# A change to a kernel

A Trainium2 kernel in raw Bass. Each change is traced through the code before it is run; then its result is given, and at the end why.

## The inputs

From the reference program:

~~~python
D_MODEL = 1024
BATCH = 1
SEQ = 512
DEPTH = 1
GRID_W = 64
CTX_LEN = 256
N_Q_HEADS = 8
N_KV_HEADS = 2
HEAD_DIM = 64
GROUP = N_Q_HEADS // N_KV_HEADS
ATTN_DIM = N_Q_HEADS * HEAD_DIM
KV_DIM = N_KV_HEADS * HEAD_DIM
CONV_DIM = D_MODEL - ATTN_DIM
MIX_DIM = ATTN_DIM + CONV_DIM
CONV_K = 3
OFF_K = ATTN_DIM
OFF_V = OFF_K + KV_DIM
OFF_B = OFF_V + KV_DIM
OFF_C = OFF_B + CONV_DIM
OFF_U = OFF_C + CONV_DIM
MIX_IN_DIM = OFF_U + CONV_DIM
D_FF = 2816
N_MOD = 9
ROPE_THETA = 10000.0
Q_BLOCK = 128
ATTN_SCALE = HEAD_DIM ** -0.5
EPS = 1e-6
CHUNK = 64
N_META = 16
DN_HEADS = 8
DN_DK = 128
DN_DV = 256
DN_CONV = 4
DN_QK = DN_HEADS * DN_DK
DN_V = DN_HEADS * DN_DV
SB_HEADS = 8
SB_DH = 128
SB_W = SB_HEADS * SB_DH
SB_BLOCK = 128
D_FF_2 = -(-8 * D_MODEL // (3 * 256)) * 256
PROJ_WIDTH = 2 * DN_QK + 2 * DN_V + 2 * DN_HEADS + 3 * SB_W + 2 * D_MODEL
RMS_EPS = 1e-6
L2_EPS = 1e-6
_drawn_inputs = setup_inputs
def setup_inputs(seed=0):
    out = dict(first_inputs(seed))
    for name, value in second_inputs(seed + 1).items():
        if name != "x":
            out[name + "_2"] = value
    return out
def setup_inputs(seed=0):
    import zlib
    import numpy as np
    out = dict(_drawn_inputs(seed))
    spreads = {}
    factors = {'norm_ffn1': 5.793,
     'q_norm': 8.0,
     'k_norm': 8.0,
     'attn_out_norm': 4.316,
     'conv_out_norm': 4.358,
     'norm_ffn2': 6.478,
     'norm_mix_gain_2': 4.062,
     'dn_out_norm_gain_2': 8.0,
     'sb_q_norm_gain_2': 27.492,
     'sb_k_norm_gain_2': 26.957,
     'norm_ffn_gain_2': 12.953}
    for name, (base, spread) in spreads.items():
        noise = np.random.default_rng([zlib.crc32(name.encode()), seed]).standard_normal(out[name].shape)
        drawn = base * np.exp(spread * noise) if base else spread * noise
        out[name] = __import__('jax').numpy.asarray(drawn.astype(out[name].dtype))
    for name, factor in factors.items():
        out[name] = (out[name] * factor).astype(out[name].dtype)
    return out
~~~

## The kernel

This version passes the check below. Parts that the changes do not touch are left out, as marked.

~~~python
from contextlib import ExitStack
import concourse.bass as bass
from concourse import mybir
BASE = 16512
TOP = 229344
P = 128
F32 = mybir.dt.float32
F32R = mybir.dt.float32r
ALU = mybir.AluOpType
ACT = mybir.ActivationFunctionType
AX = mybir.AxisListType
D = 1024
KT = 8
TX = 512
TC = 256
T1 = TX + TC
T2 = 528
NH = 8
FF = 22
FF_PARTS = [(0, 8), (8, 7), (15, 7)]
CH = 128
EPS = 1e-6
SMALL = {}
# ... lines 24 to 30 left out
NSMALL = _at
CONST = {}
# ... lines 33 to 37 left out
NCONST = _at
# ... lines 39 to 42 left out
    def ada(j):
        plan.extend(("w_ada", 8 * j + i, 8, False) for i in range(8))
    def ffn(n):
        for p, (f0, nf) in enumerate(FF_PARTS):
            for f in range(f0, f0 + nf):
                plan.append((f"w_in{n}", f, 8, True))
                plan.append((f"w_in{n}", FF + f, 8, True))
            plan.extend((f"w_out{n}_{p}", o, nf, True) for o in range(KT))
# ... lines 51 to 82 left out
def width(ap):
    n = 1
    for d in ap.shape[1:]:
        n *= d
    return n
class Queues:
    def __init__(self, nc, ctx):
        self.nc = nc
        self.ctx = ctx
        self.engines = {"pe": nc.tensor, "act": nc.scalar, "dve": nc.vector, "pool": nc.gpsimd, "sp": nc.sync}
        self.queue = {e: [] for e in self.engines}
        self.sem = {e: self.semaphore(f"s_{e}") for e in ("pe", "act", "dve", "pool")}
        self.count = {e: 0 for e in self.sem}
        self.seen = {e: {} for e in self.engines}
        self.dma_count = {}
        self.table = None
        self.clock = {e: 0.0 for e in self.engines}
        self.dma_clock = 0.0
        self.done = {}
    def semaphore(self, name):
        return self.ctx.enter_context(self.nc.semaphore(name))
    def wait(self, eng, after):
        for tok in after:
            if tok is None:
                continue
            name, sem, value = tok
            if self.seen[eng].get(name, 0) < value:
                self.seen[eng][name] = value
                self.queue[eng].append(lambda e, sem=sem, value=value: e.wait_ge(sem, value))
    def when(self, after):
        return max((self.done[t[0], t[2]] for t in after if t is not None), default=0.0)
    def do(self, eng, instruction, after=(), mark=True, cost=300.0):
# ... lines 115 to 122 left out
        sem = self.sem[eng]
        self.queue[eng].append(lambda e: instruction(e).then_inc(sem, 1))
        self.done[eng, self.count[eng]] = self.clock[eng]
        return self.last(eng)
    def last(self, eng):
        return (eng, self.sem[eng], self.count[eng])
    def dma(self, eng, out, in_, name_sem, after=()):
        name, sem = name_sem
        self.wait(eng, after)
        self.dma_count[name] = self.dma_count.get(name, 0) + 16
        self.queue[eng].append(lambda e: e.dma_start(out, in_).then_inc(sem, 16))
        self.clock[eng] = max(self.clock[eng], self.when(after)) + 50.0
        self.dma_clock = max(self.dma_clock, self.clock[eng]) + 1500.0
        self.done[name, self.dma_count[name]] = self.dma_clock + 1500.0
        return (name, sem, self.dma_count[name])
    def act(self, out, in_, func, after=(), **kw):
        cost = 0.83 * width(out) + 100.0
        if func in (ACT.Exp, ACT.Ln, ACT.Silu, ACT.Sigmoid) and self.table not in ("exp", func):
            cost += 1300.0
        if func in (ACT.Exp, ACT.Ln) and self.table != "exp":
            self.queue["act"].append(lambda e: e.preload_act_table_set("natural_log_exp_and_others"))
            self.table = "exp"
        elif func in (ACT.Silu, ACT.Sigmoid):
            self.table = func
        return self.do("act", lambda e: e.activation(out, in_, func, **kw), after, cost=cost)
    def copy(self, out, in_, after=()):
        return self.act(out, in_, ACT.Copy, after)
    def tt(self, out, a, b, op, after=(), eng="dve"):
        return self.do(eng, lambda e: e.tensor_tensor(out, a, b, op), after,
                       cost=(2.25 if eng == "pool" else 1.04) * width(out) + 70.0)
    def ts(self, out, a, s1, s2, op0, op1, after=(), eng="dve"):
        if s2 is None:
            return self.do(eng, lambda e: e.tensor_scalar(out, a, s1, None, op0), after,
                           cost=0.7 * width(out) + 70.0)
        return self.do(eng, lambda e: e.tensor_scalar(out, a, s1, s2, op0, op1), after,
                       cost=0.7 * width(out) + 70.0)
    def stt(self, out, a, s, b, op0, op1, after=()):
        return self.do("dve", lambda e: e.scalar_tensor_tensor(out=out, in0=a, scalar=s, in1=b, op0=op0, op1=op1),
                       after, cost=1.04 * width(out) + 70.0)
    def mm(self, out, lhsT, rhs, start, stop, after=(), mark=True):
        fast = lhsT.dtype == F32R
        return self.do("pe", lambda e: e.matmul(out, lhsT, rhs, start=start, stop=stop), after, mark,
                       cost=max(width(out) / 2.4, 107.0) if fast else max(1.68 * width(out), 107.0))
    def tr(self, out, in_, ident, after=(), mark=True):
        return self.do("pe", lambda e: e.transpose(out, in_, ident), after, mark, cost=109.0)
class Mem:
    def __init__(self, nc, at):
        self.nc, self.at = nc, at
    def put(self, name, shape, dt=F32):
        n = 4
        for d in shape[1:]:
            n *= d
        t = self.nc.alloc_sbuf_tensor_at(name, shape, dt, offset=self.at)
        self.at += (n + 31) // 32 * 32
        assert self.at <= TOP, (name, self.at - TOP)
        return t
class Bank:
    def __init__(self, ap):
        self.ap = ap
        self.free = []
        self.taken = None
class Pool:
    def __init__(self, banks, q=None):
        self.banks = banks
        self.n = 0
        self.q = q
    def take(self):
        if self.q is not None:
            b = min((b for b in self.banks if b.free is not b.taken), key=lambda b: self.q.when(b.free))
            b.taken = b.free
            return b
        b = self.banks[self.n % len(self.banks)]
        self.n += 1
        return b
class Weights:
    RAW = 4
    PARTS = 3
    AHEAD = 2
    def __init__(self, q, mem, dram, plan):
        self.q, self.dram, self.plan = q, dram, plan
        sb = lambda name, dt: mem.put(name, [P, 8, P], dt)
        self.raw = [sb(f"w_raw{i}", F32) for i in range(self.RAW)]
        self.hi = [sb(f"w_hi{i}", F32R) for i in range(self.PARTS)]
        self.lo = [sb(f"w_lo{i}", F32R) for i in range(self.PARTS)]
        self.sems = [(f"s_w{i}", q.semaphore(f"s_w{i}")) for i in range(self.RAW)]
        self.loaded = []
        self.raw_free = {}
        self.part_free = []
        self.split = {}
        self.n_split = 0
        self.n_unit = 0
        self.used = 0
        self.now = None
        self.lo_engine = "dve"
        self.pump()
    def pump(self):
        while len(self.loaded) < len(self.plan):
            n = len(self.loaded)
            if n >= self.RAW and n - self.RAW not in self.raw_free:
                break
            name, i, nt, _ = self.plan[n]
            s = n % self.RAW
            self.loaded.append(self.q.dma("sp", self.raw[s][:, 0:nt, :].rearrange("p a b -> p (a b)"),
                                          self.dram[name][i], self.sems[s], self.raw_free.get(n - self.RAW, ())))
    def split_next(self):
        n = self.n_split
        self.n_split += 1
        name, i, nt, parts = self.plan[n]
        if not parts:
            return
        s = n % self.RAW
        m = self.used
        self.used += 1
        r = m % self.PARTS
        free = [self.part_free[m - self.PARTS]] if m >= self.PARTS else []
        raw, hi, lo = self.raw[s][:, 0:nt, :], self.hi[r][:, 0:nt, :], self.lo[r][:, 0:nt, :]
        t_hi = self.q.copy(hi, raw, [self.loaded[n], *free])
        t_lo = self.q.tt(lo, raw, hi.bitcast(F32), ALU.subtract, [self.loaded[n], t_hi, *free], eng=self.lo_engine)
        self.raw_free[n] = (t_hi, t_lo)
        self.split[n] = (hi, lo, [t_hi, t_lo])
        self.pump()
    def next(self, key):
        n = self.n_unit
        self.n_unit += 1
        name, i, nt, parts = self.plan[n]
        assert (name, i) == key, (key, self.plan[n])
        while self.n_split < len(self.plan) and self.n_split <= n + self.AHEAD:
            if self.used - len(self.part_free) >= self.PARTS and self.plan[self.n_split][3]:
                break
            self.split_next()
        self.now = n
        if parts:
            return self.split[n]
        return self.raw[n % self.RAW][:, 0:nt, :], None, [self.loaded[n]]
    def release(self, tok):
        if self.plan[self.now][3]:
            self.part_free.append(tok)
        else:
            self.raw_free[self.now] = (tok,)
            self.pump()
BLOCKED = "blocked"
def weave(q, streams):
    live = [[s, ()] for s in streams]
    def advance(x):
        x[1] = next(x[0], None)
        if x[1] is None:
            live.remove(x)
# ... lines 270 to 277 left out
def drive(main, filler, ratio):
    owed = 0.0
    for _ in main:
        owed += ratio
        while owed >= 1:
            owed -= 1
            if next(filler, "end") == "end":
                owed = -1e9
    for _ in filler:
        pass
def run(steps):
    while True:
        try:
            next(steps)
        except StopIteration as e:
            return e.value
def program(nc, ins, out):
    with ExitStack() as ctx:
        q = Queues(nc, ctx)
        build(q, ins, out)
        block = ctx.enter_context(nc.Block())
        for name, reg in (("pe", block.tensor), ("act", block.scalar), ("dve", block.vector),
                          ("pool", block.gpsimd), ("sp", block.sync)):
            def run(eng, name=name):
                for step in q.queue[name]:
                    step(eng)
            reg(run)
COLS1 = [(0, 512), (512, 256)]
COLSX = [(0, 512)]
COLS2 = [(0, 264), (264, 264)]
def halves(ap, cols):
    if cols == COLS2:
        return ap.rearrange("p (a b) -> p a b", a=2)[:, :, 0:264]
    return ap[:, 0:sum(n for _, n in cols)]
def as_halves(ap, cols):
    return ap.rearrange("p (a b) -> p a b", a=2) if cols == COLS2 else ap
class Ops:
    def __init__(self, q, mem, ins):
        self.q = q
        self.small = mem.put("small", [P, NSMALL])
        self.const = mem.put("const", [P, NCONST])
        self.t_rstd = None
        self.t_small = q.dma("act", self.small[:], ins["small"], ("s_load", q.semaphore("s_load")))
        self.t_const = q.dma("act", self.const[:], ins["const"], ("s_load2", q.semaphore("s_load2")))
    def sm(self, name, i=0, n=1, rows=(0, P)):
        a, _ = SMALL[name]
        return self.small[rows[0]:rows[1], a + i:a + i + n]
    def cs(self, name, r=P, n=P, i=0):
        a, _ = CONST[name]
        return self.const[0:r, a + i * P:a + i * P + n]
    def product_steps(self, key, xh, xl, cols, pool, ready):
        q = self.q
        wh, wl, t_w = self.W.next(key)
        b = pool.take()
        nt = wh.shape[1]
        tok = None
        for k in range(nt):
            after = [*(t_w if k == 0 else ()), *(b.free if k == 0 else ()),
                     ready[k] if isinstance(ready, list) else ready]
            for i, (c0, n) in enumerate(cols):
                for p, (w, x) in enumerate(((wh, xh), (wh, xl), (wl, xh))):
                    end = i == len(cols) - 1 and k == nt - 1 and p == 2
                    tok = q.mm(b.ap[:, i * 512:i * 512 + n], w[:, k, :], x[:, k, c0:c0 + n], k == 0 and p == 0,
                               k == nt - 1 and p == 2, after, mark=end)
                    after = ()
            if k < nt - 1:
                yield ()
        self.W.release(tok)
        return b, tok
    def product(self, *args):
        return run(self.product_steps(*args))
    def parts(self, hi, lo, src, after=(), eng="dve"):
        t = self.q.copy(hi, src, after)
        return self.q.tt(lo, src, hi.bitcast(F32), ALU.subtract, [t, *after], eng=eng)
    def rstd(self, src, scale, eps, v, t, y, after):
        q = self.q
        b = q.act(t, src, ACT.Ln, [*after, self.t_const, self.t_rstd], scale=scale, bias=self.cs("eps", n=1))
        a = q.ts(v, src, scale, eps, ALU.mult, ALU.add, [b])
        c = q.act(y, t, ACT.Exp, [b], scale=-0.5)
        q.stt(t, y, -0.5, v, ALU.mult, ALU.mult, [c])
        q.tt(t, t, y, ALU.mult)
        self.t_rstd = q.stt(y, t, 1.5, y, ALU.add, ALU.mult)
        return a, self.t_rstd
class Stats:
    def __init__(self, o, acc, sq, cols):
        self.o, self.acc, self.sq, self.cols = o, acc, sq, cols
        self.n = 0
        self.free = [None, None]
        self.t = None
    def add(self, src, after):
        q, i = self.o.q, self.n % 2
        if self.n == 0:
            self.t = q.act(self.acc, src, ACT.Square, after)
        else:
            a = q.act(self.sq[i], src, ACT.Square, [*after, self.free[i]])
            self.t = q.tt(self.acc, self.acc, self.sq[i], ALU.add, [a, self.t], eng="pool")
            self.free[i] = self.t
        self.n += 1
    def finish(self, pool, dim, v, t, y, after=()):
        q, cols = self.o.q, self.cols
        b = pool.take()
        for i, (c0, n) in enumerate(cols):
            m = q.mm(b.ap[:, 512 * i:512 * i + n], self.o.cs("ones"), self.acc[:, c0:c0 + n], True, True,
                     [self.t, self.o.t_const, *b.free])
        f, r = self.o.rstd(halves(b.ap, cols), 1.0 / dim, EPS, as_halves(v, cols), as_halves(t, cols),
                           as_halves(y, cols), [m, q.last("dve"), *after])
        b.free = [f]
        return r
def build(q, ins, out):
    nc, ctx = q.nc, q.ctx
    ps = ctx.enter_context(nc.psum_tensor("ps", [P, 8, 512], F32))
    flat = ps[:].rearrange("p a b -> p (a b)")
    mem = Mem(nc, BASE)
    o = Ops(q, mem, ins)
    W = o.W = Weights(q, mem, ins, unit_plan())
    sm, cs = o.sm, o.cs
    def pairs(lo, hi):
        return Pool([Bank(flat[:, i * 1024:(i + 1) * 1024]) for i in range(lo, hi)])
    def singles(lo, hi):
        return Pool([Bank(ps[:, i, :]) for i in range(lo, hi)])
    def load(name, dst, src, after=(), eng="act"):
        return q.dma(eng, dst, src, (name, q.semaphore(name)), after)
    def everyone():
        return [q.last(e) for e in q.sem]
    def barrier(*more):
        toks = everyone() + list(more)
        for eng in q.sem:
            q.wait(eng, toks)
        q.wait("sp", more)
    M = mem.put("M", [P, 9, KT, 2])
    AM = mem.put("AM", [P, 3, KT, 2])
    GM = mem.put("GM", [P, 2, KT, 2])
    sc = mem.put("sc", [P, 16])
    t_sc = q.act(sc[:], sm("c", 0, 16), ACT.Silu, [o.t_small])
    low = mem.at
    high = low + 2 * 4 * TX * 4 + 512
    x_spill = nc.dram_tensor("x_spill", (P, KT, TX), F32).ap()
    h_spill = nc.dram_tensor("h_spill", (P, KT, T2), F32).ap()
    mem = Mem(nc, low)
    mixc = mem.put("mixc", [P, 4, TX])
    att = mem.put("att", [P, 4, TX])
    mem = Mem(nc, high)
    xh = mem.put("x1h", [P, KT, T1], F32R)
    xl = mem.put("x1l", [P, KT, T1], F32R)
    after_xn = mem.at
    X = mem.put("X", [P, KT, T1])
    hh = mem.put("h1h", [P, 8, T1], F32R)
    hl = mem.put("h1l", [P, 8, T1], F32R)
    tm = [mem.put(f"f1_t{i}", [P, T1])[:] for i in range(6)]
    row = mem.put("row", [2, 2, 512])
    def ada(j, pool):
        toks = []
        for u in range(2):
            b = pool.take()
            for v in range(4):
                w, _, t_w = W.next(("w_ada", 8 * j + 4 * u + v))
                w = w.rearrange("p a b -> p (a b)").rearrange("p (a b) -> p a b", a=2)
                for i in range(2):
                    k = 2 * v + i
                    tok = q.mm(b.ap[0:2, 0:512], sc[:, 2 * k:2 * k + 2], w[:, i, :], k == 0, k == KT - 1,
                               [*t_w, *b.free, t_sc], mark=i == 1)
                W.release(tok)
            e = q.copy(row[:, u, :], b.ap[0:2, 0:512], [tok])
            b.free = [e]
            toks.append(e)
        b = pool.take()
        for i in range(8):
            m = q.tr(b.ap[:, 2 * i:2 * i + 2], row[:, i // 4, (i % 4) * P:(i % 4 + 1) * P], cs("ident", 2, 2),
                     [*toks, o.t_const, *b.free], mark=i == 7)
        bias = sm("b_ada", 8 * j, 8).unsqueeze(2).broadcast_to([P, 8, 2])
        b.free = [q.tt(M[:, j, :, :], b.ap[:, 0:16].rearrange("p (a b) -> p a b", b=2), bias, ALU.add, [m])]
    def scales(i, j, gain):
        g = sm(gain, 0, 8).unsqueeze(2).broadcast_to([P, KT, 2])
        return q.stt(AM[:, i, :, :], M[:, j, :, :], 1.0, g, ALU.add, ALU.mult)
    def modulate(X, y, r, groups, A, B, h, l, s):
        out_toks = []
        for k in range(KT):
            t = s[k % len(s)]
            before = [out_toks[k - len(s)]] if k >= len(s) else []
            m = q.tt(t, X[:, k, :], y, ALU.mult, [r, *before], eng="pool" if k % 3 == 2 else "dve")
            for g, (c0, n) in enumerate(groups):
                m = q.ts(t[:, c0:c0 + n], t[:, c0:c0 + n], A(k, g), B(k, g), ALU.mult, ALU.add, [m])
            out_toks.append(o.parts(h[:, k, :], l[:, k, :], t, [m]))
        return out_toks
    def scaled(X, y, r, gain, h, l, s):
        out_toks = []
        for k in range(KT):
            t = s[k % len(s)]
            m = q.stt(t, X[:, k, :], sm(gain, k), y, ALU.mult, ALU.mult, [r, *out_toks[k - len(s):k - len(s) + 1]]
                      if k >= len(s) else [r])
            out_toks.append(o.parts(h[:, k, :], l[:, k, :], t, [m]))
        return out_toks
# ... lines 470 to 501 left out
    GX = [(0, TX)]
    def Af(i):
        return lambda k, g: AM[:, i, k, g:g + 1]
    def Bf(j):
        return lambda k, g: M[:, j, k, g:g + 1]
    def Gf(i):
        return lambda k, g: GM[:, i, k, g:g + 1]
# ... lines 509 to 531 left out
    mem = Mem(nc, after_xn)
    row = mem.put("row2", [2, 2, 512])
    const1 = mem.put("const1", [P, NCONST1])
    t_c1 = load("s_c1", const1[:], ins["const1"], everyone(), "sp")
    def c1(name):
        a, n = CONST1[name]
        return const1[:, a:a + n]
# ... lines 539 to 545 left out
    PT = [mem.put(f"PT{i}", [P, 6, TX]) for i in range(2)]
# ... lines 547 to 552 left out
        raw, v, w, y, sqv = (a[:, 0:T] for a in qkt)
        e = q.copy(raw, halves(b.ap, cols), [tok, q.last("dve"), q.last("pool")])
        b.free = [e]
        a = q.act(sqv, raw, ACT.Square, [e])
        b2 = pool.take()
        for i, (c0, n) in enumerate(cols):
            m = q.mm(b2.ap[:, c0:c0 + n], c1("ones64"), sqv[:, c0:c0 + n], True, True, [a, t_c1, *b2.free])
        f, r = o.rstd(b2.ap[:, 0:T], 1.0 / 64, EPS, v, w, y, [m])
        b2.free = [f]
# ... lines 562 to 568 left out
        b3.free = [x2]
# ... lines 570 to 581 left out
    b.free = [e]
# ... lines 583 to 588 left out
        src = b.ap[:, 0:384].rearrange("p (a b) -> p a b", b=P)
# ... lines 590 to 600 left out
        bb.free = list(all_free)
# ... lines 602 to 680 left out
    mem = Mem(nc, high)
# ... lines 682 to 684 left out
    H = mem.put("H", [P, KT, T2])
    hh = mem.put("h2h", [P, 8, T2], F32R)
    hl = mem.put("h2l", [P, 8, T2], F32R)
    tm = [mem.put(f"f2_t{i}", [P, T2])[:] for i in range(6)]
# ... lines 689 to 691 left out
    XV = H[:, :, 16:T2]
# ... lines 693 to 695 left out
    t = [None] * 8
    for half, (src, gain) in enumerate(((mixc, "conv_out"), (att, "attn_out"))):
        st = Stats(o, (tmx[5], tv[2])[half], [tv[0], tv[1]], COLSX)
        for k in range(4):
            st.add(src[:, k, :], [q.last("dve")])
        r = st.finish(pool, 512, tmx[0], tmx[1], tmx[4], [])
        done = []
        for k in range(4):
            y = (tmx[2], tmx[3])[k % 2]
            m = q.stt(y, src[:, k, :], sm(gain, k), tmx[4], ALU.mult, ALU.mult, [r])
            kk = 4 * (1 - half) + k
            t[kk] = o.parts(mh[:, kk, :], ml[:, kk, :], y, [m])
    st = Stats(o, tmx[5], [tv[0], tv[1]], COLSX)
    for k in range(KT):
        b, tok = o.product(("w_mix_out", k), mh, ml, COLSX, pool, t)
        b.free = [q.stt(XV[:, k, :], b.ap[:, 0:TX], M[:, 5, k, 0:1], XV[:, k, :], ALU.mult, ALU.add,
                        [tok, *t_h])]
        st.add(XV[:, k, :], b.free)
    r = st.finish(pool, D, tmx[0], tmx[1], tmx[4], [q.last("act")])
    t = modulate(XV, tmx[4], r, GX, Af(2), Bf(6), mh, ml, [tmx[0], tmx[1], tmx[2], tmx[3]])
    st = Stats(o, tmx[5], [tv[0], tv[1]], COLSX)
    ffn("2", XV, COLSX, GX, mh, ml, hh[:, :, 0:TX], hl[:, :, 0:TX], Gf(1), pool,
        ([tmx[0], tmx[1]], [tmx[2], tmx[3]]), t, st)
    r = st.finish(pool, D, tmx[0], tmx[1], tmx[4], [q.last("act")])
    st = Stats(o, tm[5], [tm[2], tm[3]], COLS2)
    for k in range(KT):
        m = q.stt(XV[:, k, :], XV[:, k, :], sm("final_norm", k), tmx[4], ALU.mult, ALU.mult, [r])
        st.add(H[:, k, :], [m])
    t_spill = load("s_hsp", h_spill, H[:], everyone(), "sp")
    r = st.finish(pool, D, tm[0], tm[1], tm[4], [q.last("act")])
    t_n = scaled(H, tm[4], r, "norm_mix2", Nh, Nl, [tm[0], tm[1], tm[2], tm[3]])
    barrier(t_spill)
    acc = Mem(nc, low).put("acc", [P, KT, T2])
    pool = pairs(0, 2)
    chain = singles(4, 8)
    chain.q = q
    W.lo_engine = "pool"
    delta_net(o, Mem(nc, after_n), ins, Nh, Nl, t_n, acc, pool, chain)
    barrier()
    stick(o, Mem(nc, after_n), Nh, Nl, acc, pool, chain)
    barrier()
    W.lo_engine = "dve"
    t_h = load("s_hback", H[:], h_spill, [t_spill, *everyone()], "sp")
    pool = pairs(0, 4)
    t = [o.parts(Nh[:, k, :], Nl[:, k, :], acc[:, k, :]) for k in range(KT)]
    st = Stats(o, tm[5], [tm[2], tm[3]], COLS2)
    for k in range(KT):
        b, tok = o.product(("w_o2", k), Nh, Nl, COLS2, pool, t)
        x = as_halves(H[:, k, :], COLS2)
        b.free = [q.tt(x, x, halves(b.ap, COLS2), ALU.add, [tok, t_h])]
        st.add(H[:, k, :], b.free)
    r = st.finish(pool, D, tm[0], tm[1], tm[4], [q.last("act")])
    t = scaled(H, tm[4], r, "norm_ffn_2", Nh, Nl, [tm[0], tm[1], tm[2], tm[3]])
    t = ffn("3", H, COLS2, None, Nh, Nl, hh, hl, None, pool, ([tm[0], tm[1]], [tm[2], tm[3]]), t, None)
    t = load("s_out", out, H[:, :, 16:T2], [t], "sp")
    q.wait("sp", [t])
def delta_net(o, mem, ins, hn_h, hn_l, t_n, acc, pool, chain):
    q, W, sm, cs = o.q, o.W, o.sm, o.cs
    WIDE = [(0, P, 4), (4, 16, 1)]
    GROUPS = [(0, P, 2), (2, P, 2), (4, 16, 1)]
    SIZES = [P] * 4 + [16]
    ha = lambda ap: as_halves(ap, COLS2)
    sel = mem.put("sel", [64, NH * P])
    t_sel = q.dma("sp", sel[:], ins["sel"], ("s_sel", q.semaphore("s_sel")), [q.last(e) for e in q.sem])
    gbt = mem.put("gbt", [64, T2])
    gcol = mem.put("gcol", [P, 5, 16])
    nb = mem.put("nb", [P, 5, 8])
    rm = [mem.put(f"r{i}", [P, T2])[:] for i in range(6)]
    QK = [mem.put(f"qk{s}", [P, 2, T2]) for s in range(3)]
    VV = [mem.put(f"vv{s}", [P, 2, T2]) for s in range(2)]
    ZZ = mem.put("zz", [P, 2, T2])
    craw = mem.put("craw", [P, T2 + 3])
    gB = mem.put("gB", [P, T2])
    DT = mem.put("DT", [P, 5, P])
    AT2 = [mem.put(f"AT{i}", [P, 5, P]) for i in range(2)]
    LT = mem.put("LT", [P, 5, P])
    LM = [mem.put(f"LM{i}", [P, 5, P]) for i in range(2)]
    UT2 = [mem.put(f"UT{i}", [P, 2, 5, P]) for i in range(2)]
    Xm = mem.put("Xm", [P, 5, P])
# ... lines 775 to 778 left out
    S = mem.put("S", [P, 2 * P])
    R = mem.put("R", [P, 2 * P])
    V = mem.put("V", [P, 2 * P])
# ... lines 782 to 784 left out
    q.do("pool", lambda e: e.memset(craw[:], 0.0))
    t_z = q.do("pool", lambda e: e.memset(gbt[:], 0.0))
    b, tok = o.product(("w_proj", 0), hn_h, hn_l, COLS2, pool, t_n)
    za, ea, la = (rm[i][0:8, :] for i in range(3))
    eb = rm[3][32:40, :]
    q.ts(ha(za), halves(b.ap, COLS2)[0:8], sm("dt_bias", 0, 1, (0, 8)), None, ALU.add, None, [tok])
    q.stt(ea, za, -1.0, za, ALU.mult, ALU.max)
    f = q.ts(ha(eb), halves(b.ap, COLS2)[32:40], -1.0, None, ALU.mult, None)
    b.free = [f]
    t = q.act(ea, ea, ACT.Exp, [f], scale=-1.0)
    t = q.act(la, ea, ACT.Ln, [t], bias=1.0)
    q.act(eb, eb, ACT.Exp, [f])
    al = rm[4][0:8, 0:1]
# ... lines 798 to 807 left out
    t_g = q.do("dve", lambda e: e.reciprocal(gbt[32:40, :], eb))
# ... lines 809 to 811 left out
    for c0, n, C in WIDE:
        src = b.ap[0:n, 40 * c0:40 * (c0 + C)].rearrange("p (a b) -> p a b", b=40)
# ... lines 814 to 816 left out
    b.free = [t_col]
    projected, qk_ready, v_ready, z_ready, prepped, turned, inverse, scanned, normed, merged = \
        ({} for _ in range(10))
    last = {}
    def project(h, tiles):
        for i in tiles:
# ... lines 823 to 840 left out
            else:
                dst = QK[h % 3][:, i, :] if i < 2 else VV[h % 2][:, i - 2, :]
                free = normed.get(h - 3) if i < 2 else turned.get(h - 2)
                e = q.copy(ha(craw[:, 3:T2 + 3]), halves(b.ap, COLS2), [tok, last.get("craw"), t_z])
                b.free = [e]
                name, base = (("conv_q", h), ("conv_k", h), ("conv_v", 2 * h), ("conv_v", 2 * h + 1))[i]
                tiles_ = 16 if name == "conv_v" else 8
                def tap(j, dst=dst, name=name, base=base, n=tiles_, e=e, free=free):
                    if j == 0:
                        t = q.ts(dst, craw[:, 0:T2], sm(name, base), None, ALU.mult, None, [e, free])
                    else:
                        t = q.stt(dst, craw[:, j:j + T2], sm(name, j * n + base), dst, ALU.mult, ALU.add)
                    last["craw"] = t
                late.extend(lambda j=j, tap=tap: tap(j) for j in range(4))
# ... lines 855 to 857 left out
    def normalized(h):
        if h < NH:
            qk, vv = QK[h % 3], VV[h % 2]
            while late:
                late.pop(0)()
            t = q.act(qk[:], qk[:], ACT.Silu, [last["craw"]])
            a = q.act(rm[0], qk[:, 0, :], ACT.Square, [t, last.get("ones")])
            v_ready[h] = q.act(vv[:], vv[:], ACT.Silu)
        if h >= 2:
            z_ready[h - 2] = q.act(ZZ[:], ZZ[:], ACT.Silu, [last["z", h - 2]])
        if h >= NH:
            yield ()
            return
        for i in range(2):
            sqv, v, w, y = rm[0], rm[1], rm[2], rm[5]
            if i:
                a = q.act(sqv, qk[:, i, :], ACT.Square, [t, last.get("ones")])
            yield [a]
            b = chain.take()
            b2 = chain.take()
            for (c0, n), bk in zip(COLS2, (b, b2)):
                m = q.mm(bk.ap[:, 0:n], cs("ones"), sqv[:, c0:c0 + n], True, True, [a, *bk.free])
            last["ones"] = m
            for (c0, n), bk in zip(COLS2, (b, b2)):
                f, r = o.rstd(bk.ap[:, 0:n], 1.0, EPS, v[:, c0:c0 + n], w[:, c0:c0 + n], y[:, c0:c0 + n], [m])
                bk.free = [f]
            t_n2 = q.stt(qk[:, i, :], qk[:, i, :], float(P) ** -0.5 if i == 0 else 1.0, y, ALU.mult,
                         ALU.mult, [t, r])
        qk_ready[h] = t_n2
        yield ()
    late = []
    def tok3(ap, c0, n, C):
        return ap[:, c0 * P:c0 * P + C * n].rearrange("p (a b) -> p a b", b=n)
    def wide(ap, n, C):
        return ap.unsqueeze(1).broadcast_to([n, C, n])
    def prepare(h):
        s = h % 2
        qf, kf = (QK[h % 3][:, i, :] for i in range(2))
        v0, v1 = (VV[s][:, i, :] for i in range(2))
        AT, UT, kd, vb, gl = AT2[s], UT2[s], kd2[s], vb2[s], gl2[s]
        bB = rm[3]
        free = scanned.get(h - 2)
        for dst, r in ((gB[:], 0), (bB, 32)):
            for i, (c0, n) in enumerate(COLS2):
                b = chain.take()
                m = q.mm(b.ap[:, 0:n], sel[r:r + 8, h * P:(h + 1) * P], gbt[r:r + 8, c0:c0 + n], True, True,
                         [t_g, t_sel, *b.free])
                t_b = q.copy(dst[:, c0:c0 + n], b.ap[:, 0:n], [m, last.get("gB"), last.get("bB")])
                b.free = [t_b]
            yield ()
        for c0, n, C in WIDE:
            g3 = tok3(gB[0:n, :], c0, n, C)
            col = gcol[0:n, c0:c0 + C, h:h + 1]
            dt = DT[0:n, c0:c0 + C, 0:n]
            for c in range(C):
                t = q.ts(dt[:, c, :], g3[:, c, :], gcol[0:n, c0 + c, h:h + 1], 0.0, ALU.subtract, ALU.min,
                         [t_b, t_col, free, last.get("DT")])
            t = q.act(dt, dt, ACT.Exp, [t])
            q.tt(ekd[0:n, c0:c0 + C].unsqueeze(2), g3[:, :, n - 1:n], col, ALU.subtract)
            t_dt = q.tt(dt, dt, wide(cs("incl", n, n), n, C), ALU.mult, [t])
            t_db = q.tt(LT[0:n, c0:c0 + C, 0:n], dt, tok3(bB[0:n, :], c0, n, C), ALU.mult,
                        [t_dt, t_b], eng="pool")
        last["bB"] = t_db
        t_e = t_dt
        for c0, n, C in WIDE:
# ... lines 923 to 925 left out
        while h not in qk_ready:
            yield BLOCKED
        t_in = qk_ready[h]
        yield [t_in]
        t_u = {}
        for c0, n, C in WIDE:
            b, b2 = chain.take(), chain.take()
            for c in range(C):
                cc = slice((c0 + c) * P, (c0 + c) * P + n)
                m = q.mm(b.ap[0:n, c * n:(c + 1) * n], kf[:, cc], kf[:, cc], True, True, [t_in, *b.free],
                         mark=c == C - 1)
            for c in range(C):
                cc = slice((c0 + c) * P, (c0 + c) * P + n)
                m2 = q.mm(b2.ap[0:n, c * n:(c + 1) * n], kf[:, cc], qf[:, cc], True, True, b2.free,
                          mark=c == C - 1)
            dt, at, lt = (a[0:n, c0:c0 + C, 0:n] for a in (DT, AT, LT))
# ... lines 942 to 950 left out
        for c0, n, C in GROUPS:
# ... lines 952 to 958 left out
        turns, b_free = [], []
        def turn(src, dst, w, c0, n, C):
            b = chain.take()
            for c in range(C):
                m = q.tr(b.ap[0:n, c * P:(c + 1) * P], src[:, (c0 + c) * P:(c0 + c) * P + n], cs("ident"),
                         [v_ready[h], *b.free], mark=c == C - 1)
            ps3 = b.ap[0:n, 0:C * P].rearrange("p (a b) -> p a b", b=P)
            if dst is kd:
                last["kd"] = m
                col = ekd[0:n, c0:c0 + C].unsqueeze(2).broadcast_to([n, C, P])
            else:
                col = gcol[0:n, c0:c0 + C, 8 + h:9 + h].broadcast_to([n, C, P])
            b.free = b_free[:] = [q.tt(dst[0:n, c0:c0 + C, w:w + P], ps3, col, ALU.mult, [m, t_kd])]
        for src, dst, w in ((kf, kd, 0), (v0, vb, 0), (v1, vb, P)):
# ... lines 973 to 1029 left out
    def scan(h):
        s = h % 2
        qf, kf = (QK[h % 3][:, i, :] for i in range(2))
# ... lines 1033 to 1035 left out
        for c, n in enumerate(SIZES):
# ... lines 1037 to 1047 left out
            b = chain.take()
            m = q.mm(b.ap[0:n, 0:256], UT[0:n, 0, c, 0:n], rhs, True, True, [t_r, *inverse[h], *b.free])
            t_v = q.copy(V[0:n, :], b.ap[0:n, 0:256], [m])
            b.free = [t_v]
            yield [t_v]
            bo = chain.take()
            if c < 4:
                b = chain.take()
                m2 = q.mm(b.ap[:, 0:256], kd[0:n, c, :], V[0:n, :], True, True, [t_v, *b.free])
            for x in range(2):
                ob = bo.ap[:, x * P:x * P + n]
                if c:
                    q.mm(ob, S[:, x * P:(x + 1) * P], qf[:, cc], True, False, [t_s, *bo.free], mark=False)
                m = q.mm(ob, V[0:n, x * P:(x + 1) * P], AT[0:n, c, 0:n], c == 0, True, [t_v, *bo.free],
                         mark=x == 1)
            if c < 4:
                if c:
                    t_s = q.stt(S[:], S[:], gl[:, c:c + 1], b.ap[:, 0:256], ALU.mult, ALU.add, [m2, m])
                else:
                    t_s = q.ts(S[:], b.ap[:, 0:256], 1.0, None, ALU.mult, None, [m2, last.get("S")])
                b.free = [t_s]
            t_o = q.copy(O[:, :, cc], bo.ap[:, 0:2 * P].rearrange("p (a b) -> p a b", a=2)[:, :, 0:n],
                         [m, normed.get(h - 2)])
            bo.free = [t_o]
            if c < 4:
                yield [t_s]
        last["S"] = m
        last["O", h] = t_o
        scanned[h] = m
        yield ()
    def norm(h):
        qf, kf = (QK[h % 3][:, i, :] for i in range(2))
        O, y = O2[h % 2], rm[4]
        sqs = (qf, kf)
        for x in range(2):
            a = q.act(sqs[x], O[:, x, :], ACT.Square, [last["O", h], scanned[h]])
        yield [a]
        for i, (c0, n) in enumerate(COLS2):
            b = chain.take()
            for x in range(2):
                m = q.mm(b.ap[:, 0:n], cs("ones"), sqs[x][:, c0:c0 + n], x == 0, x == 1, [a, *b.free])
            f, r = o.rstd(b.ap[:, 0:n], 1.0 / 256, EPS, kf[:, c0:c0 + n], qf[:, c0:c0 + n],
                          y[:, c0:c0 + n], [m])
            b.free = [f]
            yield ()
        for x in range(2):
            q.stt(O[:, x, :], O[:, x, :], sm("dn_gain", x), y, ALU.mult, ALU.mult, [r])
        last["gained"] = q.last("dve")
        while h not in z_ready or (h and h - 1 not in merged):
            yield BLOCKED
        for x in range(2):
            w = q.tt(O[:, x, :], O[:, x, :], ZZ[:, x, :], ALU.mult, [z_ready[h]])
            t = o.parts(oh[:, x, :], ol[:, x, :], O[:, x, :], [w, merged.get(h - 1)], eng="pool")
            yield ()
        normed[h] = t
        yield ()
    def branch(h):
        t_in = normed[h]
        for u in range(2):
            wh, wl, t_w = W.next(("w_bdn", 2 * h + u))
            for j in range(4):
                k8 = 4 * u + j
                b = pool.take()
                for i, (c0, n) in enumerate(COLS2):
                    for k in range(2):
                        for p, (w, x) in enumerate(((wh, oh), (wh, ol), (wl, oh))):
                            end = k == 1 and p == 2
                            tok = q.mm(b.ap[:, 512 * i:512 * i + n], w[:, 2 * j + k, :], x[:, k, c0:c0 + n],
                                       k == 0 and p == 0, end, [*t_w, t_in, *b.free], mark=end and i == 1)
                if j == 3:
                    W.release(tok)
                a = ha(acc[:, k8, :])
                if h == 0:
                    b.free = [q.ts(a, halves(b.ap, COLS2), 1.0, None, ALU.mult, None, [tok])]
                else:
                    b.free = [q.tt(a, a, halves(b.ap, COLS2), ALU.add, [tok])]
                if late:
                    late.pop(0)()
                yield ()
        merged[h] = tok
    def until(done, h):
        if h != -1 and h != -2:
            while h not in done:
                yield BLOCKED
    def units():
        for h in range(NH + 2):
            if h < NH:
                yield from until(projected, h)
            if h >= 2:
                yield from until(projected, ("z", h - 2))
            yield from normalized(h)
# ... lines 1139 to 1157 left out
    def heads(part, *before):
        for h in range(NH):
            for done, back in before:
                yield from until(done, h - back)
            yield from part(h)
    weave(q, [heads(scan, (prepped, 0)), heads(norm, (scanned, 0)), heads(prepare, (scanned, 2)), units(), fills()])
def stick(o, mem, hn_h, hn_l, acc, pool, chain):
    q, W, sm, cs = o.q, o.W, o.sm, o.cs
    SIZES = [P] * 4 + [16]
    ha = lambda ap: as_halves(ap, COLS2)
# ... lines 1168 to 1181 left out
    def gates(base, a, add):
        for k in range(KT):
            b, tok = yield from o.product_steps(("w_proj", base + k), hn_h, hn_l, COLS2, pool, None)
            t = rm[3 + k % 2]
            e = q.act(ha(t), halves(b.ap, COLS2), ACT.Sigmoid, [tok, q.last("dve")])
            b.free = [e]
            q.tt(a[:, k, :], a[:, k, :], t, ALU.mult, [e])
            if add is not None:
                q.tt(add[:, k, :], add[:, k, :], a[:, k, :], ALU.add)
            yield
# ... lines 1192 to 1214 left out
    def spans(jb):
        lo = jb * P
        if T2 - lo > 512:
            return [(lo, 264), (lo + 264, 264)]
        return [(lo, T2 - lo)]
    def scores(h):
        s = h % 2
        qf, kf, vf = (Fs[s][:, i, :] for i in range(3))
        Z, SP, vt = Zs[s], SPs[s], vts[s]
        t_in = [ready[s], state["t"]]
        free = z_used[s]
        for c0, n, C in ((0, P, 4), (4, 16, 1)):
# ... lines 1227 to 1252 left out
    def weights(h):
# ... lines 1254 to 1276 left out
        for c0, w in COLS2:
# ... lines 1278 to 1291 left out
        yield
    def branch(h, t_in):
        wh, wl, t_w = W.next(("w_bsb", h))
        for k in range(KT):
            b = pool.take()
            for i, (c0, n) in enumerate(COLS2):
                for p, (w, x) in enumerate(((wh, oh), (wh, ol), (wl, oh))):
                    tok = q.mm(b.ap[:, 512 * i:512 * i + n], w[:, k, :], x[:, 0, c0:c0 + n], p == 0, p == 2,
                               [*t_w, t_in, *b.free], mark=p == 2 and i == 1)
            a = ha(accs[:, k, :])
            if h == 0:
                b.free = [q.ts(a, halves(b.ap, COLS2), 1.0, None, ALU.mult, None, [tok])]
            else:
                b.free = [q.tt(a, a, halves(b.ap, COLS2), ALU.add, [tok])]
            if k % 2:
                yield
        W.release(tok)
        o_free[0] = tok
    def both(one, two):
        for _ in one:
            yield
            next(two, None)
            yield
        yield from two
# ... lines 1316 to 1319 left out
        def filler(h=h, t_prev=t_o[0]):
            p = project(h + 2) if h + 2 < NH else iter(())
            for _ in zip(range(8), p):
                yield
            if h:
                yield from branch(h - 1, t_prev)
            yield from p
# ... lines 1327 to 1329 left out
def _tiles(np, w, rows=None):
    k, n = w.shape
    return np.ascontiguousarray(w.reshape(k // P, P, n // P, P).transpose(2, 1, 0, 3)).reshape(n // P, P, k)
def _constants(np):
    i = np.arange(P)
    c = np.zeros((P, NCONST), np.float32)
    def put(name, a, at=0):
        c[:, CONST[name][0] + at:CONST[name][0] + at + a.shape[1]] = a
    put("ident", np.eye(P, dtype=np.float32))
    put("ones", np.ones((P, P), np.float32))
    put("tri", (i[:, None] >= i[None, :]).astype(np.float32))
    put("incl", (i[None, :] >= i[:, None]).astype(np.float32))
    put("eps", np.full((P, 1), EPS, np.float32))
    put("strict", (i[None, :] > i[:, None]).astype(np.float32))
    for lv in range(7):
        b = 1 << lv
        m = (i[:, None] // (2 * b) == i[None, :] // (2 * b)) & ((i[:, None] // b) % 2 == 0) & \
            ((i[None, :] // b) % 2 == 1)
        put("level", m.astype(np.float32), lv * P)
    c1 = np.zeros((P, NCONST1), np.float32)
    c1[:, 0:128] = (i[:, None] // 64 == i[None, :] // 64)
    rot = np.zeros((P, P), np.float32)
    for a in range(0, P, 2):
        rot[a + 1, a] = -1.0
        rot[a, a + 1] = 1.0
    c1[:, 128:256] = rot
    tok = np.arange(TX)
    inv = (np.float32(10000.0) ** (-np.arange(16, dtype=np.float32) / np.float32(16))).astype(np.float32)
    row = (tok // 64).astype(np.float32)
    col = (tok % 64).astype(np.float32)
    ang = np.concatenate([row[:, None] * inv, col[:, None] * inv], axis=-1).astype(np.float32)
    pos = (i % 64) // 2
    c1[:, 256:768] = np.cos(ang).T[pos]
    c1[:, 768:1280] = np.sin(ang).T[pos]
    sel = np.zeros((64, NH * P), np.float32)
    for h in range(NH):
        sel[h, h * P:(h + 1) * P] = 1.0
        sel[32 + h, h * P:(h + 1) * P] = 1.0
    return c, c1, sel
def kernel(**inputs):
    import numpy as np
    import concourse.bacc as bacc
    from concourse.bass_utils import run_bass_kernel_spmd
    g = {k: np.asarray(v) for k, v in inputs.items()}
    def cols(v):
        return v.reshape(-1, P).T
    def feat(x):
        return x.T.reshape(KT, P, -1).transpose(1, 0, 2)
    a = {}
    sm = np.zeros((P, NSMALL), np.float32)
    def put(name, v, rows=P):
        s, n = SMALL[name]
        sm[0:rows, s:s + n] = v
    put("b_ada", cols(g["b_ada"][0]))
# ... lines 1384 to 1388 left out
    put("k_norm", np.concatenate([g["k_norm"][0]] * 2)[:, None])
    put("attn_out", cols(g["attn_out_norm"][0]))
    put("conv_out", cols(g["conv_out_norm"][0]))
    put("conv_w", cols(g["conv_w"][0].reshape(-1)))
    put("norm_mix2", cols(g["norm_mix_gain_2"][0]))
    put("norm_ffn_2", cols(g["norm_ffn_gain_2"][0]))
    for n in "qkv":
        put("conv_" + n, cols(g[f"conv_{n}_2"][0].reshape(-1)))
    put("dn_gain", cols(g["dn_out_norm_gain_2"][0]))
    put("sbq", g["sb_q_norm_gain_2"][0][:, None])
    put("sbk", g["sb_k_norm_gain_2"][0][:, None])
    put("a_log", g["dn_a_log_2"][0][:, None], NH)
    put("dt_bias", g["dn_dt_bias_2"][0][:, None], NH)
    put("c", np.stack([cols(g["c"][0]), cols(g["c_ctx"])], axis=2).reshape(P, 16))
    a["small"] = sm
    a["const"], a["const1"], a["sel"] = _constants(np)
    a["x"] = np.concatenate([feat(g["x"][0]), feat(g["ctx"][0])], axis=2).reshape(P, -1)
    a["meta"] = np.ascontiguousarray(feat(g["meta_tokens_2"]))
    a["w_ada"] = np.ascontiguousarray(
        g["w_ada"][0].reshape(4, 2, P, 18, 512).transpose(3, 0, 2, 1, 4)).reshape(72, P, 1024)
    for n, wi, wo in (("1", "w_ffn1_in", "w_ffn1_out"), ("2", "w_ffn2_in", "w_ffn2_out"),
                      ("3", "w_ffn_in_2", "w_ffn_out_2")):
        a[f"w_in{n}"] = _tiles(np, g[wi][0])
        for p, (f0, nf) in enumerate(FF_PARTS):
            a[f"w_out{n}_{p}"] = _tiles(np, g[wo][0][f0 * P:(f0 + nf) * P])
    w = g["w_mix_in"][0]
    k0, k1 = w[:, 512:576], w[:, 576:640]
    order = [w[:, 0:512], k0, k0, k1, k1, w[:, 640:768]]
    for i in range(4):
        for base in (768, 1280, 1792):
            order.append(w[:, base + i * P:base + (i + 1) * P])
    a["w_mix_in"] = _tiles(np, np.concatenate(order, axis=1))
    a["w_mix_out"] = _tiles(np, g["w_mix_out"][0])
    w = g["w_in_2"][0]
    z = np.zeros((D, 24), np.float32)
    order = [w[:, 6144:6152], z, w[:, 6152:6160], z, np.zeros((D, 64), np.float32)]
    for h in range(NH):
        order += [w[:, h * P:(h + 1) * P], w[:, 1024 + h * P:1024 + (h + 1) * P],
# ... lines 1427 to 1436 left out
    ins = {n: nc.dram_tensor("in_" + n, v.shape, F32, kind="ExternalInput").ap() for n, v in a.items()}
    out = nc.dram_tensor("out", (P, KT, TX), F32, kind="ExternalOutput").ap()
    program(nc, ins, out)
    r = run_bass_kernel_spmd(nc, [{"in_" + n: v for n, v in a.items()}], core_ids=[0])
    y = r.results[0]["out"]
    return np.ascontiguousarray(y.transpose(1, 0, 2).reshape(D, TX).T).reshape(1, TX, D)
~~~

## The check

Each version is built for the chip and then run in the instruction-level simulator with its race detector on. The run must end, and the outputs must be finite and agree with the reference within bounds. A version can fail by a data race, a semaphore race, a deadlock, NaN or inf, wrong values, a read of memory that it has not written, or a refusal by the build. The simulator fills memory that was never written with NaN and refuses most reads of bytes that still belong to an earlier tile. The race detector takes semaphore waits and drains, with what follows from them, as order. Queue order serves between TensorE's matmuls and transposes, except in the row-tile case below; on another engine it does not order a compute instruction's write after an earlier compute instruction's read, whatever the distance. It also counts as data races, when nothing orders them, two engines on one PSUM bank and 32-partition quadrant, reads included; two matmuls from different row tiles of one tiling mode into one bank and quadrant; and two Pool instructions in which different Q7 cores both read or both write the same 16 partitions, the cores being counted from each operand's start partition. A wait on an engine's compute instruction covers its earlier compute instructions. Most reads of SBUF or PSUM bytes last written under another tensor's name are refused, padding included.

## Change 1, to the kernel above

~~~diff
--- before.py
+++ after.py
@@ -195,9 +195,9 @@
         self.n += 1
         return b
 class Weights:
-    RAW = 4
-    PARTS = 3
-    AHEAD = 2
+    RAW = 3
+    PARTS = 4
+    AHEAD = 3
     def __init__(self, q, mem, dram, plan):
         self.q, self.dram, self.plan = q, dram, plan
         sb = lambda name, dt: mem.put(name, [P, 8, P], dt)
@@ -248,6 +248,8 @@
         assert (name, i) == key, (key, self.plan[n])
         while self.n_split < len(self.plan) and self.n_split <= n + self.AHEAD:
             if self.used - len(self.part_free) >= self.PARTS and self.plan[self.n_split][3]:
+                break
+            if self.n_split >= len(self.loaded):
                 break
             self.split_next()
         self.now = n
@@ -316,7 +318,6 @@
         self.q = q
         self.small = mem.put("small", [P, NSMALL])
         self.const = mem.put("const", [P, NCONST])
-        self.t_rstd = None
         self.t_small = q.dma("act", self.small[:], ins["small"], ("s_load", q.semaphore("s_load")))
         self.t_const = q.dma("act", self.const[:], ins["const"], ("s_load2", q.semaphore("s_load2")))
     def sm(self, name, i=0, n=1, rows=(0, P)):
@@ -351,13 +352,12 @@
         return self.q.tt(lo, src, hi.bitcast(F32), ALU.subtract, [t, *after], eng=eng)
     def rstd(self, src, scale, eps, v, t, y, after):
         q = self.q
-        b = q.act(t, src, ACT.Ln, [*after, self.t_const, self.t_rstd], scale=scale, bias=self.cs("eps", n=1))
+        b = q.act(t, src, ACT.Ln, [*after, self.t_const], scale=scale, bias=self.cs("eps", n=1))
         a = q.ts(v, src, scale, eps, ALU.mult, ALU.add, [b])
         c = q.act(y, t, ACT.Exp, [b], scale=-0.5)
         q.stt(t, y, -0.5, v, ALU.mult, ALU.mult, [c])
         q.tt(t, t, y, ALU.mult)
-        self.t_rstd = q.stt(y, t, 1.5, y, ALU.add, ALU.mult)
-        return a, self.t_rstd
+        return a, q.stt(y, t, 1.5, y, ALU.add, ALU.mult)
 class Stats:
     def __init__(self, o, acc, sq, cols):
         self.o, self.acc, self.sq, self.cols = o, acc, sq, cols
@@ -423,8 +423,9 @@
     X = mem.put("X", [P, KT, T1])
     hh = mem.put("h1h", [P, 8, T1], F32R)
     hl = mem.put("h1l", [P, 8, T1], F32R)
-    tm = [mem.put(f"f1_t{i}", [P, T1])[:] for i in range(6)]
     row = mem.put("row", [2, 2, 512])
+    tmem = Mem(nc, low)
+    tm = [(tmem if i < 5 else mem).put(f"f1_t{i}", [P, T1])[:] for i in range(6)]
     def ada(j, pool):
         toks = []
         for u in range(2):
@@ -728,7 +729,7 @@
     acc = Mem(nc, low).put("acc", [P, KT, T2])
     pool = pairs(0, 2)
     chain = singles(4, 8)
-    chain.q = q
+    chain.q = pool.q = q
     W.lo_engine = "pool"
     delta_net(o, Mem(nc, after_n), ins, Nh, Nl, t_n, acc, pool, chain)
     barrier()
@@ -755,8 +756,6 @@
     GROUPS = [(0, P, 2), (2, P, 2), (4, 16, 1)]
     SIZES = [P] * 4 + [16]
     ha = lambda ap: as_halves(ap, COLS2)
-    sel = mem.put("sel", [64, NH * P])
-    t_sel = q.dma("sp", sel[:], ins["sel"], ("s_sel", q.semaphore("s_sel")), [q.last(e) for e in q.sem])
     gbt = mem.put("gbt", [64, T2])
     gcol = mem.put("gcol", [P, 5, 16])
     nb = mem.put("nb", [P, 5, 8])
@@ -873,14 +872,13 @@
             if i:
                 a = q.act(sqv, qk[:, i, :], ACT.Square, [t, last.get("ones")])
             yield [a]
-            b = chain.take()
-            b2 = chain.take()
-            for (c0, n), bk in zip(COLS2, (b, b2)):
-                m = q.mm(bk.ap[:, 0:n], cs("ones"), sqv[:, c0:c0 + n], True, True, [a, *bk.free])
+            b = pool.take()
+            for j, (c0, n) in enumerate(COLS2):
+                m = q.mm(b.ap[:, 512 * j:512 * j + n], cs("ones"), sqv[:, c0:c0 + n], True, True, [a, *b.free])
             last["ones"] = m
-            for (c0, n), bk in zip(COLS2, (b, b2)):
-                f, r = o.rstd(bk.ap[:, 0:n], 1.0, EPS, v[:, c0:c0 + n], w[:, c0:c0 + n], y[:, c0:c0 + n], [m])
-                bk.free = [f]
+            f, r = o.rstd(halves(b.ap, COLS2), 1.0, EPS, ha(v), ha(w), ha(y), [m, last.get("l2")])
+            last["l2"] = r
+            b.free = [f]
             t_n2 = q.stt(qk[:, i, :], qk[:, i, :], float(P) ** -0.5 if i == 0 else 1.0, y, ALU.mult,
                          ALU.mult, [t, r])
         qk_ready[h] = t_n2
@@ -900,8 +898,8 @@
         for dst, r in ((gB[:], 0), (bB, 32)):
             for i, (c0, n) in enumerate(COLS2):
                 b = chain.take()
-                m = q.mm(b.ap[:, 0:n], sel[r:r + 8, h * P:(h + 1) * P], gbt[r:r + 8, c0:c0 + n], True, True,
-                         [t_g, t_sel, *b.free])
+                m = q.mm(b.ap[:, 0:n], cs("ident")[r:r + 8, r + h:r + h + 1].broadcast_to([8, P]), gbt[r:r + 8, c0:c0 + n], True, True,
+                         [t_g, *b.free])
                 t_b = q.copy(dst[:, c0:c0 + n], b.ap[:, 0:n], [m, last.get("gB"), last.get("bB")])
                 b.free = [t_b]
             yield ()
@@ -1082,14 +1080,14 @@
         for x in range(2):
             a = q.act(sqs[x], O[:, x, :], ACT.Square, [last["O", h], scanned[h]])
         yield [a]
+        b = pool.take()
         for i, (c0, n) in enumerate(COLS2):
-            b = chain.take()
             for x in range(2):
-                m = q.mm(b.ap[:, 0:n], cs("ones"), sqs[x][:, c0:c0 + n], x == 0, x == 1, [a, *b.free])
-            f, r = o.rstd(b.ap[:, 0:n], 1.0 / 256, EPS, kf[:, c0:c0 + n], qf[:, c0:c0 + n],
-                          y[:, c0:c0 + n], [m])
-            b.free = [f]
-            yield ()
+                m = q.mm(b.ap[:, 512 * i:512 * i + n], cs("ones"), sqs[x][:, c0:c0 + n], x == 0, x == 1,
+                         [a, *b.free])
+        f, r = o.rstd(halves(b.ap, COLS2), 1.0 / 256, EPS, ha(kf), ha(qf), ha(y), [m])
+        b.free = [f]
+        yield ()
         for x in range(2):
             q.stt(O[:, x, :], O[:, x, :], sm("dn_gain", x), y, ALU.mult, ALU.mult, [r])
         last["gained"] = q.last("dve")
@@ -1103,6 +1101,7 @@
         yield ()
     def branch(h):
         t_in = normed[h]
+        yield [t_in]
         for u in range(2):
             wh, wl, t_w = W.next(("w_bdn", 2 * h + u))
             for j in range(4):
@@ -1361,11 +1360,7 @@
     pos = (i % 64) // 2
     c1[:, 256:768] = np.cos(ang).T[pos]
     c1[:, 768:1280] = np.sin(ang).T[pos]
-    sel = np.zeros((64, NH * P), np.float32)
-    for h in range(NH):
-        sel[h, h * P:(h + 1) * P] = 1.0
-        sel[32 + h, h * P:(h + 1) * P] = 1.0
-    return c, c1, sel
+    return c, c1
 def kernel(**inputs):
     import numpy as np
     import concourse.bacc as bacc
@@ -1401,7 +1396,7 @@
     put("dt_bias", g["dn_dt_bias_2"][0][:, None], NH)
     put("c", np.stack([cols(g["c"][0]), cols(g["c_ctx"])], axis=2).reshape(P, 16))
     a["small"] = sm
-    a["const"], a["const1"], a["sel"] = _constants(np)
+    a["const"], a["const1"] = _constants(np)
     a["x"] = np.concatenate([feat(g["x"][0]), feat(g["ctx"][0])], axis=2).reshape(P, -1)
     a["meta"] = np.ascontiguousarray(feat(g["meta_tokens_2"]))
     a["w_ada"] = np.ascontiguousarray(
~~~

### Trace

1. The diff in order.
   - `Weights`: `RAW` 4→3, `PARTS` 3→4, `AHEAD` 2→3. `next` gains a break on `self.n_split >= len(self.loaded)`.
   - `Ops.rstd`: the `t_rstd` wait is removed.
   - `build`: `f1_t0..4` move to `low`; `f1_t5` follows `row`. `pool.q` is set beside `chain.q`.
   - `delta_net`: tile `sel`, its DMA and `t_sel` go. `prepare` takes a broadcast column of `ident` as lhsT.
   - `normalized` and `norm`: two chain singles become one pool pair (PSUM banks 0-3), with one `rstd` over 2×264 columns, and in `normalized` a `last["l2"]` token. `norm` loses a yield.
   - `branch` yields `[t_in]` before `W.next`.
   - Host: `sel` is dropped.

2. Weight ring, raw side. At start `pump` loads units 0, 1, 2 and stops at 3, because `0 not in self.raw_free`. `next(0)` with `AHEAD` 3 walks `n_split` over 0..3. Units 0-2 come from `w_ada` if the plan begins there; they have no parts, so nothing is freed. At 3, `self.loaded[n]` would not exist for a parts unit, and the new break stops there. After `release`, `raw_free[0]` is set and unit 3 loads into slot 0. Can `next(n)` find n unsplit? Loading n needs `raw_free[n-3]`, set when n-3 was split or released, so n is loaded. The DMA into slot n%3 waits `(t_hi, t_lo)` or the PE token, which covers every reader of the raw tile.

3. Weight ring, parts side. A split of part m writes slot m%4 and waits `part_free[m-4]`. The guard `self.used - len(self.part_free) >= self.PARTS` admits m only with at least m-3 releases, so index m-4 exists. A current unit is refused only if four earlier ones are unreleased. The old limit of three was met by the same callers, so four is looser.

4. Space. Weight tiles are 4096 bytes per partition: 4+6=10 before, 3+8=11 now, so every later offset rises 4096. `delta_net` gives back `sel`, NH*P*4 = 4096, and is level. The first phase loses five tiles of 3072 and is 11264 bytes lower in all. Five such tiles take 15360 from `low`; `high - low` is 2*4*512*4+512 = 16896, so they stop short of `x1h`. The attention and `stick` totals grow by 4096 and are partly left out; they cannot be formed.

5. `f1_t0..4` now share bytes with `mixc` and `att`. Is a late read of a temporary racing the first write of `mixc`? `modulate` ends each k with `o.parts(...)`, whose final DVE subtract follows the ACT copy, and whose token enters `out_toks`. `product_steps` makes PE wait `ready[k]` for each k. A value for `mixc` or `att` comes from such a product, so it follows those reads, `y` included. The conv and attention writers are left out, but that dependency is in the data. After the second `Mem(nc, high)`, `tm` is rebound to `f2_t`, so no old-name read remains in print.

6. Removal of `t_rstd`. The fear is ACT's Ln overwriting `t` while DVE still reads it for the previous call. Caller by caller:
   - `Stats.finish` passes `q.last("dve")`, which covers it.
   - `qk_norm` begins with a copy waiting `q.last("dve")` on ACT, and Ln follows it through `m`.
   - `normalized` passes `last["l2"]`, the previous `r` on the same `w`. At head 0 it is None, but Ln waits `m`, which waits `a`, whose Silu waited `last["craw"]`, a DVE tap issued after the set-up work on `rm[2]`.
   - `stick`'s project is left out, so any `rstd` there cannot be checked.

7. `norm` in detail. Ln writes `qf` after `m`, the last PE reader, and the DVE write of `kf` waits Ln. Exp writes `rm[4]`, read by the two gain `stt`s of the preceding head. Does anything hold it back? In the preceding `norm`, `o.parts(..., [w, ...])` starts with an ACT copy waiting `w`, a DVE multiply after both `stt`s. ACT has therefore passed a DVE count above them before the next Exp. That closes it without `t_rstd`.

8. `normalized`, `y = rm[5]`. At i=0 `t_n2` reads `y` on DVE just after `r`. At i=1 Exp writes `y`, and Ln waits only `m` and `l2 = r`, one count below `t_n2`. Is that new? The old first half waited `t_rstd`, the same `r` unless another `rstd` ran between, and at head 0 no `norm` exists to supply one. What orders it is an ACT wait on a later DVE count across `yield [a]`, for instance the `craw` copy on `last["craw"]` after new taps, or Exp on `dt` in `prepare`. The `weave` and `fills` lines that settle it are partly left out. So the distance is unproved in print, and for heads where a `norm` once intervened it is slightly thinner. This is the weakest place.

9. PSUM pair. Each half writes 264 fp32 columns at 512*j, inside its own 2 KiB bank, as the Trainium skill's PSUM page requires of one matmul. Each matmul is its own group, or in `norm` an x=0/x=1 pair completed in one bank before the other bank starts, so no `first_mm` clears an open sum. ACT reads both banks in Ln, then DVE in `ts` after `[b]`; `b.free = [f]` is that DVE token, so it covers both readers. No two engines meet in a bank.

10. `pool.q`. `take` skips banks whose `free is taken`. `product_steps` may hold one pair across yields; `normalized`, `norm` and `branch` take and set `b.free` with no yield between. With one product held, one pair is left, so `min` has an element. Round-robin could have handed out the held pair; the new choice cannot. In `stick`, printed users also assign a fresh list each time.

11. The `ident` operand. `cs("ident")[r:r+8, r+h:r+h+1]` has ones only at row r+h, so lhsT.T @ gbt gives row r+h to all 128 outputs, exactly as `sel` did. Partitions start at 0 or 32 on both operands, which match and sit on row-group boundaries. The repeated column is a free-dimension step of 0, dim 0 still stepping one row; the skill's weight-load limits concern FWL, which excludes fp32. `t_sel` is gone, and `t_const` was waited by PE at the `ada` transposes. `t_g` remains. The host no longer supplies `sel`, and no printed reader remains.

12. `branch`'s new yield precedes `W.next`. The yielded list has the form other weave streams use. If `fills` runs project and branch in sequence, unit order is kept; those lines are left out, and the assert in `next` would expose a shift at build.

13. Weighing. No printed line gives a certain failure. The riskiest access is Exp onto `rm[5]` against `t_n2`, whose `rstd` wait reaches only `r` both before and after, with intermediate ACT waits closing it. Behind it come `stick`'s unseen `rstd` and space. For the removed wait, `last["l2"]` and the ACT copy on `w` close the visible cases. The forecast is a pass, with a data race the chief alternative.

Verdict before the run: it passes the check (chance of passing: 64 in 100).

### Result

The version failed with a data race.

~~~text
RaceCondition: Single-core race (core 0)
WRITE(r5_121) without proper synchronization with prior op READ(r5_121) which is DVE instruction #734, but this WRITE is only synchronized with DVE instructions through #733.
Prior Instruction I-25087 : DVE TensorScalarPtr wait:S[s_dve]>=733 out=[dt.float32@qk0_122_set:[[1056, 128], [1, 528]]] in=[dt.float32@qk0_122_set:[[1056, 128], [1, 528]], 0.08838834764831845, dt.float32@r5_121_set:[[528, 128], [1, 528]]] op0=AluOpType.mult reverse0=False op1=AluOpType.mult reverse1=False apply_transpose=False is_tensor_scalar_addr=False is_scalar_tensor_tensor=True is_tensor_tensor_scan=False negate_second_output=False  update:S[s_dve]++1
Current Instruction I-19952 : ACT Activation wait:S[s_act]>=536 out=[dt.float32@r5_121_set:[[528, 128], [1, 528]]] in=[dt.float32@r2_118_set:[[528, 128], [1, 528]], 0, -0.5, 0] func=ActivationFunctionType.Exp  update:S[s_act]++1
~~~

## Trying a fix

Step 8 found this fault. `r5_121` is `rm[5]`; DVE #734 is the i=0 `t_n2`, and #733 is `r`, stored in `last["l2"]`. The i=1 Exp is ordered only through #733. The token must name `t_n2`, the last reader of `y`.

~~~diff
--- before.py
+++ after.py
@@ -878,8 +878,8 @@
             last["ones"] = m
             f, r = o.rstd(halves(b.ap, COLS2), 1.0, EPS, ha(v), ha(w), ha(y), [m, last.get("l2")])
-            last["l2"] = r
             b.free = [f]
             t_n2 = q.stt(qk[:, i, :], qk[:, i, :], float(P) ** -0.5 if i == 0 else 1.0, y, ALU.mult,
                          ALU.mult, [t, r])
+            last["l2"] = t_n2
         qk_ready[h] = t_n2
         yield ()
~~~

The next Ln makes ACT wait for the preceding `t_n2`, which follows `r` on DVE, so Ln onto `rm[2]` and Exp onto `rm[5]` are both held back, across heads too. The token is issued earlier in build order, so no cycle arises, and space is unchanged. In `norm`, the ACT copy on `w` already covers `rm[4]`. The remaining risk is a later race, likely in the left-out `rstd` use of `stick`; a pass is more probable. Chance of passing: 79 in 100.

The patched version passed the check.

The pass confirms that waiting on `t_n2` closes the reported race, and no later one showed. It cures the fault and keeps the whole change; the patched version was not run on a chip. The next Ln can no longer overlap `t_n2`. No other printed place needs mending. The forecast guessed at left-out lines of `stick`, and the run reported no race there.

## Why change 1 failed

The rule comes from the check: a write on one engine must be ordered after an earlier read on another, here by waits that reach the reader or a later compute instruction of its engine, directly or through other engines. A wait on the instruction that made the value stops short of the reader.

Before the change the first half of the `i == 1` pass had the same distance, unless another `rstd` ran in between, since `t_rstd` also stopped at `r`. What protected it, and which changed line took that order away, is not shown by the printed lines. An ACT wait of another stream, or a PE wait on the `free` token of a `chain` bank, may have reached past `t_n2`.

On a chip the engines are unsynchronized and the Trainium skill's overview calls unordered access a real hazard. Ln delays Exp by roughly the length of `t_n2`, so actual damage is uncertain and not run.

The trace in hindsight. Step 8 reached the exact pair and rightly called it unproved and the weakest place, but it still named what orders the pair. It supposed "an ACT wait on a later DVE count across `yield [a]`", for instance a `craw` copy, without any printed line that makes such an instruction run between the two passes. A wait of another stream orders Exp only if the build happens to queue it in between, and no printed line forces that, so step 8 should have remained a finding.

Step 13 then wrote "with intermediate ACT waits closing it", turning an unproved guess into a closing line, and that `last["l2"]` helps to close the visible cases. Step 6 asked only about `t`, which is `w` in `normalized`, and for that tile its answer holds; the reader of `y` after `r` was left to step 8.

Step 7 stands: the ACT copy of `o.parts` waits `w`, which follows both gain `stt`s. The patched version leaves `norm` as the change had it, and it passed.

To carry over. When a shared scratch tile is reused by another engine, the waits must reach the tile's last reader; a token of that reader, a later token of its engine, or a chain of waits through another engine will do. A token of the instruction that produced the value, which comes before the reader, will not. Where only an interleaved stream's wait might cover the gap, count it as open unless a line forces that wait in between.
